# A change to a kernel

A Trainium2 kernel in Tile. Each change is traced through the code before it is run; then its result is given, and at the end why.

## The inputs

From the reference program:

~~~python
D_MODEL = 1024
BATCH = 1
SEQ = 1024
DEPTH = 1
N_MIXERS = 4
NORM_EPS = 1e-6
GLA_HEADS = 4
GLA_DK = D_MODEL // 2
GLA_DV = D_MODEL
GLA_RANK = 16
GLA_TAU = 16.0
GLA_CHUNK = 64
GLA_IN = 2 * GLA_DK + 2 * GLA_DV + GLA_RANK
RWKV_HEAD = 64
RWKV_HEADS = D_MODEL // RWKV_HEAD
RWKV_DECAY_RANK = 64
RWKV_A_RANK = 64
RWKV_GATE_RANK = 128
RWKV_GN_EPS = 64e-5
RWKV_SHIFT_MIXES = 6
SB_HEADS = 16
SB_HEAD_DIM = D_MODEL // SB_HEADS
SB_BLOCK = 128
ML_HEADS = 4
ML_DK = D_MODEL // 2
ML_DV = D_MODEL
ML_CHUNK = 64
ML_IN = 2 * ML_DK + 2 * ML_DV + 2 * ML_HEADS
FFN_DIM = 2816
CONV_WIDTH = 3
kernel_name = "hybrid_gla_rwkv7_stickbreak_mlstm_trunk"
~~~

The reference program's inputs, by name, type and shape:

~~~text
x: float32 [1, 1024, 1024]
l0_norm1: float32 [1024]
l0_gla_w_in: float32 [1024, 3088]
l0_gla_w_alpha_up: float32 [16, 512]
l0_gla_b_alpha: float32 [512]
l0_gla_out_norm: float32 [1024]
l0_gla_w_out: float32 [1024, 1024]
l0_norm2: float32 [1024]
l0_ffn_w_up: float32 [1024, 5632]
l0_ffn_conv_w: float32 [3, 5632]
l0_ffn_conv_b: float32 [5632]
l0_ffn_w_down: float32 [2816, 1024]
l1_norm1: float32 [1024]
l1_rwkv_mu: float32 [6, 1024]
l1_rwkv_w_rkv: float32 [3, 1024, 1024]
l1_rwkv_w0: float32 [1024]
l1_rwkv_w1: float32 [1024, 64]
l1_rwkv_w2: float32 [64, 1024]
l1_rwkv_a0: float32 [1024]
l1_rwkv_a1: float32 [1024, 64]
l1_rwkv_a2: float32 [64, 1024]
l1_rwkv_g1: float32 [1024, 128]
l1_rwkv_g2: float32 [128, 1024]
l1_rwkv_k_k: float32 [1024]
l1_rwkv_k_a: float32 [1024]
l1_rwkv_r_k: float32 [1024]
l1_rwkv_gn_g: float32 [1024]
l1_rwkv_gn_b: float32 [1024]
l1_rwkv_w_out: float32 [1024, 1024]
l1_norm2: float32 [1024]
l1_ffn_w_up: float32 [1024, 5632]
l1_ffn_conv_w: float32 [3, 5632]
l1_ffn_conv_b: float32 [5632]
l1_ffn_w_down: float32 [2816, 1024]
l2_norm1: float32 [1024]
l2_sb_w_qkv: float32 [1024, 3072]
l2_sb_w_out: float32 [1024, 1024]
l2_norm2: float32 [1024]
l2_ffn_w_up: float32 [1024, 5632]
l2_ffn_conv_w: float32 [3, 5632]
l2_ffn_conv_b: float32 [5632]
l2_ffn_w_down: float32 [2816, 1024]
l3_norm1: float32 [1024]
l3_ml_w_in: float32 [1024, 3080]
l3_ml_b_if: float32 [8]
l3_ml_out_norm: float32 [1024]
l3_ml_w_out: float32 [1024, 1024]
l3_norm2: float32 [1024]
l3_ffn_w_up: float32 [1024, 5632]
l3_ffn_conv_w: float32 [3, 5632]
l3_ffn_conv_b: float32 [5632]
l3_ffn_w_down: float32 [2816, 1024]
final_norm: float32 [1024]
~~~

## The kernel

This version passes the check below. Parts that the changes do not touch are left out, as marked.

~~~python
from contextlib import ExitStack, nullcontext
import concourse.bass as bass
import concourse.tile as tile
from concourse import mybir
from concourse._compat import with_exitstack
F32 = mybir.dt.float32
F32R = mybir.dt.float32r
I32 = mybir.dt.int32
AF = mybir.ActivationFunctionType
ALU = mybir.AluOpType
PSUM = bass.MemoryType.PSUM
P = 128
S = 1024
D = 1024
KT = D // P
H = 4
DK = 128
DV = 256
RANK = 16
VA = 256 + 2 * RANK
TAU = 16.0
FF = 2816
NF = FF // P
EPS = 1e-6
NG = S // P
N_WARM = 8
RAW = 4
Y_POOL = (1, 3, 5)
Y_DVE = (6,)
SQ_HP = 5
Q1_A = 2
Q1_B = 3
HALF = 512
U_QK = 0
U_V = U_QK + 2 * H
U_R = U_V + 2 * H
U_O = U_R + 8
U_F = U_O + 8
N_UNITS = U_F + 3 * NF
POOL_SPLIT = {U_F, U_F + 1, U_F + 2, U_F + 3, U_F + 4, U_F + 5}
V_N1 = 0
V_BA = V_N1 + KT
V_CW = V_BA + H
V_CB = V_CW + 6 * NF
N_VEC = V_CB + 2 * NF
@with_exitstack
def gla_convffn_kernel(
    ctx: ExitStack,
    tc: tile.TileContext,
    xT: bass.AP,
# ... lines 51 to 54 left out
    vec: bass.AP,
    bcs: bass.AP,
    cst: bass.AP,
    out: bass.AP,
):
    nc = tc.nc
    const = ctx.enter_context(tc.tile_pool(name="const", bufs=1))
    big = ctx.enter_context(tc.tile_pool(name="big", bufs=1))
    wp = ctx.enter_context(tc.tile_pool(name="wp", bufs=1))
    dram = ctx.enter_context(tc.tile_pool(name="dram", bufs=1, space=bass.MemoryType.DRAM))
    T = big.tile([P, 12, 4, HALF], F32R, name="T")
    def load_unit(i):
        raw = wp.tile([P, 1024], F32, name="raw", tag="raw", bufs=RAW)
        nc.sync.dma_start(out=raw, in_=w[i])
        return raw
    def split_unit(raw, eng):
        hi = wp.tile([P, 1024], F32R, name="whi", tag="whi", bufs=5)
        lo = wp.tile([P, 1024], F32R, name="wlo", tag="wlo", bufs=5)
        nc.scalar.copy(out=hi, in_=raw)
        eng.tensor_tensor(out=lo, in0=raw, in1=hi.bitcast(F32), op=ALU.subtract)
        return hi, lo
    def unit(i):
        return split_unit(load_unit(i), nc.gpsimd if i in POOL_SPLIT else nc.vector)
    def mm3(outs, ah, al, bh, bl, start, stop):
        n = len(outs)
        for j in range(n):
            nc.tensor.matmul(out=outs[j], lhsT=ah, rhs=bh[j], start=start, stop=False)
        for j in range(n):
            nc.tensor.matmul(out=outs[j], lhsT=ah, rhs=bl[j], start=False, stop=False)
        for j in range(n):
            nc.tensor.matmul(out=outs[j], lhsT=al, rhs=bh[j], start=False, stop=stop)
    def hid(half, kt, hl):
        return half * 4 + (kt // 4) * 2 + hl
    n1_sb = const.tile([P, KT], F32, name="n1_sb")
    vec_sb = const.tile([P, N_VEC], F32, name="vec_sb")
    ident = const.tile([P, P], F32, name="ident")
    mask = const.tile([P, P], F32, name="mask")
    ones = const.tile([P, P], F32, name="ones")
    mhalf = const.tile([P, 8], F32, name="mhalf")
    nc.gpsimd.memset(ones, 1.0)
    nc.gpsimd.memset(mhalf, -0.5)
    ones_r = const.tile([P, P], F32R, name="ones_r")
    warm = const.tile([P, 1], F32, name="warm")
    nc.scalar.activation(out=warm, in_=ones[:, 0:1], func=AF.Exp)
    nc.scalar.copy(out=ones_r, in_=ones)
    ss_o = const.tile([P, H * NG], F32, name="ss_o")
    rstd_o = const.tile([P, H * NG], F32, name="rstd_o")
    ss_2 = const.tile([P, NG], F32, name="ss_2")
    rstd_2 = const.tile([P, NG], F32, name="rstd_2")
    rstd_1 = const.tile([P, NG], F32, name="rstd_1")
    def rsqrt(dst, ss, n):
        k = ss.shape[-1]
        nc.gpsimd.tensor_scalar(out=dst, in0=ss, scalar1=1.0 / n, scalar2=EPS, op0=ALU.mult, op1=ALU.add)
        nc.gpsimd.tensor_tensor(out=dst, in0=dst, in1=mhalf[:, 0:k], op=ALU.pow)
    o_dram = dram.tile([P, NG, D], F32, name="o_dram")
    gla_stack = ExitStack()
    ps_stack = ExitStack()
    pa_stack = ExitStack()
    pa = [ctx.enter_context(tc.tile_pool(name="pa0", bufs=1, space=PSUM)),
          pa_stack.enter_context(tc.tile_pool(name="pa1", bufs=1, space=PSUM, side="right"))]
    sm = ps_stack.enter_context(tc.tile_pool(name="sm", bufs=4, space=PSUM))
    gb = gla_stack.enter_context(tc.tile_pool(name="gb", bufs=1))
    early = ExitStack()
    def mm_psum(i, shape, name):
        return pa[i].tile(shape, F32, name=name, tag=f"mm{i}")
    g1 = early.enter_context(tc.tile_pool(name="g1", bufs=1, side="right"))
    rstd_bc = g1.tile([P, S], F32, name="rstd_bc")
    ast = g1.tile([P, S], F32R, name="ast")
    ust = g1.tile([P, 4 * P], F32R, name="ust")
    sqsum = g1.tile([P, S], F32, name="sqsum", tag="tmp1")
    def tmp2():
        return g1.tile([P, S], F32, name="tmp2", tag="tmp2")
    w_ps = sm.tile([P, P], F32, name="w_ps", tag="sm")
    for _ in range(N_WARM):
        nc.tensor.matmul(out=w_ps, lhsT=ones, rhs=ones, start=True, stop=True)
    q_ps = mm_psum(0, [P, S], "q_ps")
    k_ps = mm_psum(1, [P, S], "k_ps")
    for kt in range(KT):
        i_hi, i_lo = hid(0, kt, 0), hid(0, kt, 1)
        gain = n1_sb[:, kt:kt + 1]
        if kt == 0:
            raw = g1.tile([P, S], F32, name="raw0", tag="q_f")
            nc.sync.dma_start(out=raw[:, 0:HALF], in_=xT[kt, :, 0:HALF])
            nc.sync.dma_start(out=n1_sb, in_=vec[:, V_N1:V_N1 + KT])
            wr = [wp.tile([P, 1024], F32, name="raw", tag="raw", bufs=RAW) for _ in range(2)]
            wh = [wp.tile([P, 1024], F32R, name="whi", tag="whi", bufs=5) for _ in range(2)]
            wl = [wp.tile([P, 1024], F32R, name="wlo", tag="wlo", bufs=5) for _ in range(2)]
# ... lines 142 to 145 left out
        else:
            if kt == 2:
                raw = g1.tile([P, S], F32, name="raw2", tag="k_f")
            else:
                raw = wp.tile([P, S], F32, name="raw", tag="raw", bufs=RAW)
# ... lines 151 to 172 left out
        with tc.high_priority() if kt >= SQ_HP else nullcontext():
            if kt == 0:
                nc.scalar.activation(out=sqsum, in_=raw, func=AF.Square)
            else:
                sq = g1.tile([P, S], F32, name="sq", tag="tmp2" if kt % 2 else "q_f")
# ... lines 178 to 180 left out
        for ps, whi, wlo in ((q_ps, wh[0], wl[0]), (k_ps, wh[1], wl[1])):
# ... lines 182 to 188 left out
    war = g1.tile([P, KT, RANK], F32, name="war")
# ... lines 190 to 193 left out
    nc.scalar.copy(out=wva[:, :, DV:DV + RANK], in_=war)
    nc.vector.tensor_tensor(out=wva[:, :, DV + RANK:VA], in0=war, in1=wva[:, :, DV:DV + RANK].bitcast(F32),
                            op=ALU.subtract)
    for j in range(2):
        raw = load_unit(U_V + j).rearrange("p (k c) -> p k c", c=DV)
        hi = wva[:, 4 * j:4 * j + 4, 0:DV]
        lo = wp.tile([P, 4, DV], F32R, name="wlo", tag="wlo", bufs=5)
        nc.scalar.copy(out=hi, in_=raw)
# ... lines 202 to 205 left out
    def evac_qk(q_ps, k_ps):
        q_f = g1.tile([P, S], F32, name="q_f")
        k_f = g1.tile([P, S], F32, name="k_f")
        nc.vector.scalar_tensor_tensor(out=q_f, in0=q_ps, scalar=DK ** -0.5, in1=rstd_bc,
                                       op0=ALU.mult, op1=ALU.mult)
        nc.vector.tensor_tensor(out=k_f, in0=k_ps, in1=rstd_bc, op=ALU.mult)
        return q_f, k_f
    vhi = T[:, 8, :, :].rearrange("p a (b c) -> p (a b) c", c=DV)
    vlo = T[:, 9, :, :].rearrange("p a (b c) -> p (a b) c", c=DV)
    a32 = g1.tile([P, NG, 2 * RANK], F32, name="a32")
    def v_evac(tok, v_ps):
        rs = rstd_1[:, tok:tok + 1]
        nc.scalar.activation(out=vhi[:, tok, :], in_=v_ps, func=AF.Copy, scale=rs)
        nc.vector.scalar_tensor_tensor(out=vlo[:, tok, :], in0=v_ps, scalar=rs,
                                       in1=vhi[:, tok, :].bitcast(F32), op0=ALU.mult, op1=ALU.subtract)
    def va_mm(tok):
        ps = sm.tile([P, HALF], F32, name="va_ps", tag="sm")
        cs = slice((tok % 4) * P, (tok % 4) * P + P)
        for kt in range(KT):
            xh, xl = (T[:, hid(tok // 4, kt, i), kt % 4, cs] for i in range(2))
            nc.tensor.matmul(out=ps[:, 0:VA], lhsT=xh, rhs=wva[:, kt, :], start=kt == 0, stop=False)
            nc.tensor.matmul(out=ps[:, 0:DV], lhsT=xh, rhs=wvl[kt // 4][:, kt % 4, :], start=False, stop=False)
            nc.tensor.matmul(out=ps[:, 0:DV + RANK], lhsT=xl, rhs=wva[:, kt, 0:DV + RANK], start=False,
                             stop=kt == KT - 1)
        return ps
    def va_evac(tok, ps):
        v_evac(tok, ps[:, 0:DV])
        nc.scalar.activation(out=a32[:, tok, :], in_=ps[:, DV:VA], func=AF.Copy, scale=rstd_1[:, tok:tok + 1])
    ss_1 = const.tile([P, NG], F32, name="ss_1")
    ET = mybir.EngineType
    with tc.manual_schedule(engines={ET.PE, ET.Activation, ET.DVE}):
        st_ps = sm.tile([P, NG], F32, name="st_ps", tag="sm")
# ... lines 238 to 240 left out
        nc.scalar.copy(out=ss_1, in_=st_ps)
        rsqrt(rstd_1, ss_1, D)
        va_ps = [va_mm(tok) for tok in range(3)]
        rhl = [const.tile([P, NG], F32R, name=f"rhl{i}") for i in range(2)]
        nc.vector.tensor_copy(out=rhl[0], in_=rstd_1)
        nc.vector.tensor_tensor(out=rhl[1], in0=rstd_1, in1=rhl[0].bitcast(F32), op=ALU.subtract)
        diag = [g1.tile([P, S], F32R, name=f"diag{i}", tag=f"tmp{i + 1}") for i in range(2)]
# ... lines 248 to 252 left out
        for n in range(2):
            b_ps = sm.tile([P, HALF], F32, name="b_ps", tag="sm")
# ... lines 255 to 262 left out
    for tok in (2, 3):
        va_evac(tok, va_ps[tok])
    for tok in range(4, NG):
        va_evac(tok, va_mm(tok))
    uraw = g1.tile([P, 4 * P], F32, name="uraw", tag="tmp2")
    nc.sync.dma_start(out=uraw, in_=wau)
    nc.scalar.copy(out=ust, in_=uraw)
    nc.vector.tensor_tensor(out=ust[32:64, :], in0=uraw[32:64, :], in1=ust[32:64, :].bitcast(F32),
                            op=ALU.subtract)
    arep = g1.tile([P, NG, P], F32, name="arep", tag="tmp1")
    nc.gpsimd.memset(arep, 0.0)
    nc.vector.tensor_tensor(out=arep.rearrange("p g (r c) -> p g r c", c=32)[:, :, 0:3, 0:RANK],
                            in0=a32[:, :, 0:RANK].unsqueeze(2).broadcast_to([P, NG, 3, RANK]),
                            in1=a32[:, :, RANK:].unsqueeze(2).broadcast_to([P, NG, 3, RANK]), op=ALU.add)
    def qk_mm(ps, ww, kts):
        for kt in kts:
            ks = slice(kt * P, kt * P + P)
            mm3([ps[:, 0:HALF], ps[:, HALF:S]], ww[0][:, ks], ww[1][:, ks],
                [T[:, hid(n, kt, 0), kt % 4, :] for n in range(2)],
                [T[:, hid(n, kt, 1), kt % 4, :] for n in range(2)],
                kt == 0, kt == KT - 1)
    def z_mm(h, n):
        z_ps = sm.tile([P, HALF], F32, name="z_ps", tag="sm")
        z_i = nc.tensor.matmul(out=z_ps, lhsT=ust[:, h * P:(h + 1) * P], rhs=ast[:, n * HALF:(n + 1) * HALF],
                               start=True, stop=True)
        return z_ps, z_i
    w_q1 = unit(U_QK + 2)
    ps_q1 = mm_psum(0, [P, S], "qk_ps")
    with tc.manual_schedule(engines={ET.PE}):
        qk_mm(ps_q1, w_q1, range(0, Q1_A))
        for n in range(2):
            at_ps = sm.tile([P, 4, P], F32, name="at_ps", tag="sm")
# ... lines 295 to 302 left out
    for i in range(2):
        t = gb.tile([P, P], F32, name=f"sc_f{i}")
        nc.gpsimd.memset(t, 0.0)
        sc_f.append(t)
    kT = gb.tile([P, 2, NG, P], F32R, name="kT")
    sc_n = 0
    for h in range(H):
# ... lines 310 to 322 left out
        t1 = g1.tile([P, S], F32, name="t1", tag="tmp1")
# ... lines 324 to 338 left out
        cg = gb.tile([P, NG], F32, name="cg", bufs=2)
# ... lines 340 to 352 left out
        for f, hi, lo in ((q_f, qhi, qlo), (k_f, khi, klo)):
            nc.scalar.copy(out=hi, in_=f)
            nc.vector.tensor_tensor(out=lo, in0=f, in1=hi.bitcast(F32), op=ALU.subtract)
        for q4 in range(2):
            kt_ps = sm.tile([P, 4, P], F32, name="kt_ps", tag="sm")
# ... lines 358 to 379 left out
        def scores(g):
            nonlocal sc_n
            gs = slice(g * P, (g + 1) * P)
            s_ps = sm.tile([P, P], F32, name="s_ps", tag="sm")
# ... lines 384 to 387 left out
            sch = gb.tile([P, P], F32R, name="sch", bufs=2)
            scl = gb.tile([P, P], F32R, name="scl", bufs=2)
# ... lines 390 to 392 left out
        def state(g, U):
            u_ps = sm.tile([P, DV], F32, name="u_ps", tag="sm")
            mm3([u_ps], kT[:, 0, g, :], kT[:, 1, g, :], [vhi[:, g, :]], [vlo[:, g, :]], True, True)
            Un = gb.tile([P, DV], F32, name="U", tag="U", bufs=2)
# ... lines 397 to 402 left out
            shi = gb.tile([P, DV], F32R, name="shi", bufs=2)
            slo = gb.tile([P, DV], F32R, name="slo", bufs=2)
# ... lines 405 to 409 left out
        st = (None, None, None)
        o_sb = None
        for g in range(NG):
            gs = slice(g * P, (g + 1) * P)
            stn = state(g, st[0]) if g < NG - 1 else None
            scn = scores(g + 1) if g < NG - 1 else None
            o_ps = sm.tile([P, DV], F32, name="o_ps", tag="sm")
            mm3([o_ps], sc[0], sc[1], [vhi[:, g, :]], [vlo[:, g, :]], True, g == 0)
            if g > 0:
                mm3([o_ps], qhi[:, gs], qlo[:, gs], [st[1]], [st[2]], False, True)
            if g % 2 == 0:
                o_sb = gb.tile([P, 2, DV], F32, name="o_sb", bufs=2)
            nc.vector.tensor_copy(out=o_sb[:, g % 2, :], in_=o_ps)
            junk = gb.tile([P, DV], F32, name="junk")
            nc.scalar.activation(out=junk, in_=o_ps, func=AF.Square,
                                 accum_out=ss_o[:, h * NG + g:h * NG + g + 1])
            if g % 2 == 1:
                nc.gpsimd.dma_start(out=o_dram[:, g - 1:g + 1, h * DV:(h + 1) * DV], in_=o_sb)
            sc, st = scn, stn
        rsqrt(rstd_o[:, h * NG:(h + 1) * NG], ss_o[:, h * NG:(h + 1) * NG], DV)
    pa_stack.close()
    rst = ExitStack()
    pr = rst.enter_context(tc.tile_pool(name="pr", bufs=2, space=PSUM, side="right"))
    rp = rst.enter_context(tc.tile_pool(name="rp", bufs=2, side="right"))
    onb = rp.tile([P, D], F32, name="nbc", tag="nbc", bufs=1)
    nc.gpsimd.dma_start(out=onb, in_=bcs[0])
    gla_stack.close()
    x2p = ctx.enter_context(tc.tile_pool(name="x2p", bufs=1))
    x2 = x2p.tile([P, NG, D], F32, name="x2")
    def gidx(c, half):
        return (8 + 2 * half) if c == 0 else 2 * half
    for c in range(2):
        wr = [unit(U_R + 4 * c + j) for j in range(4)]
        for tok in range(NG):
            ps = pr.tile([P, HALF], F32, name="r_ps", tag="r")
            half, cs = tok // 4, slice((tok % 4) * P, (tok % 4) * P + P)
            for kt in range(KT):
                whi, wlo = wr[kt // 2]
                wc = slice((kt % 2) * HALF, (kt % 2 + 1) * HALF)
                mm3([ps], T[:, hid(half, kt, 0), kt % 4, cs], T[:, hid(half, kt, 1), kt % 4, cs],
                    [whi[:, wc]], [wlo[:, wc]], kt == 0, kt == KT - 1)
            og = rp.tile([P, HALF], F32, name="og", bufs=3)
            nc.gpsimd.dma_start(out=og, in_=o_dram[:, tok, c * HALF:(c + 1) * HALF])
            nc.gpsimd.tensor_tensor(out=og, in0=og, in1=onb[:, c * HALF:(c + 1) * HALF], op=ALU.mult)
            sr = rp.tile([P, HALF], F32, name="sr", tag="h2")
            nc.scalar.activation(out=sr, in_=ps, func=AF.Silu, scale=rstd_1[:, tok:tok + 1])
            for hh in range(2):
                col = (2 * c + hh) * NG + tok
                hs = slice(hh * DV, (hh + 1) * DV)
                nc.vector.scalar_tensor_tensor(out=og[:, hs], in0=og[:, hs], scalar=rstd_o[:, col:col + 1],
                                               in1=sr[:, hs], op0=ALU.mult, op1=ALU.mult)
            gt_ps = sm.tile([P, 4, P], F32, name="gt_ps", tag="sm")
            for vt in range(4):
                nc.tensor.transpose(out=gt_ps[:, vt, :], in_=og[:, vt * P:(vt + 1) * P], identity=ident)
            gi = gidx(c, half)
            nc.scalar.copy(out=T[:, gi, :, cs], in_=gt_ps)
            nc.vector.tensor_tensor(out=T[:, gi + 1, :, cs], in0=gt_ps, in1=T[:, gi, :, cs].bitcast(F32),
                                    op=ALU.subtract)
            if c == 1 and tok % 2:
                nc.gpsimd.dma_start(out=x2[:, tok - 1:tok + 1, :],
                                    in_=xt[(tok - 1) * P:(tok + 1) * P, :].rearrange("(a p) d -> p a d", p=P))
    n2b = rp.tile([P, D], F32, name="nbc", tag="nbc", bufs=1)
    nc.gpsimd.dma_start(out=n2b, in_=bcs[1])
    for n in range(2):
        wo = [unit(U_O + 4 * n + j) for j in range(4)]
        ns = slice(n * HALF, (n + 1) * HALF)
        for tok in range(NG):
            ps = pr.tile([P, HALF], F32, name="o_ps2", tag="r")
            half, cs = tok // 4, slice((tok % 4) * P, (tok % 4) * P + P)
            for vt in range(KT):
                whi, wlo = wo[vt // 2]
                wc = slice((vt % 2) * HALF, (vt % 2 + 1) * HALF)
                gi = gidx(vt // 4, half)
                mm3([ps], T[:, gi, vt % 4, cs], T[:, gi + 1, vt % 4, cs],
                    [whi[:, wc]], [wlo[:, wc]], vt == 0, vt == KT - 1)
            nc.vector.tensor_tensor(out=x2[:, tok, ns], in0=ps, in1=x2[:, tok, ns], op=ALU.add)
            if n == 0:
                continue
            h2 = rp.tile([P, D], F32, name="h2", tag="h2")
            nc.scalar.activation(out=h2, in_=x2[:, tok, :], func=AF.Square, accum_out=ss_2[:, tok:tok + 1])
            rsqrt(rstd_2[:, tok:tok + 1], ss_2[:, tok:tok + 1], D)
            nc.vector.scalar_tensor_tensor(out=h2, in0=x2[:, tok, :], scalar=rstd_2[:, tok:tok + 1], in1=n2b,
                                           op0=ALU.mult, op1=ALU.mult)
            for qd in range(2):
                t_ps = sm.tile([P, 4, P], F32, name="t_ps", tag="sm")
                for dt in range(4):
                    dd = qd * 4 + dt
                    nc.tensor.transpose(out=t_ps[:, dt, :], in_=h2[:, dd * P:(dd + 1) * P], identity=ident)
                hi = 4 + half * 4 + qd * 2
                nc.scalar.copy(out=T[:, hi, :, cs], in_=t_ps)
                nc.vector.tensor_tensor(out=T[:, hi + 1, :, cs], in0=t_ps, in1=T[:, hi, :, cs].bitcast(F32),
                                        op=ALU.subtract)
    rst.close()
    ps_stack.close()
    fp = ctx.enter_context(tc.tile_pool(name="fp", bufs=1))
    pf = [ctx.enter_context(tc.tile_pool(name="pf0", bufs=1, space=PSUM, side="right")),
          ctx.enter_context(tc.tile_pool(name="pf1", bufs=2, space=PSUM))]
    fnb = fp.tile([P, D], F32, name="fnb")
    nc.gpsimd.dma_start(out=fnb, in_=bcs[2])
    ps_n = 0
    def psum(name):
        nonlocal ps_n
        i = ps_n % 4
        ps_n += 1
        if i == 0:
            return mm_psum(0, [P, S], name)
        return pf[i > 1].tile([P, S], F32, name=name, tag=f"f{i > 1}")
    def up_proj(f):
        ww = [unit(U_F + 3 * f + j) for j in range(2)]
        ps = [psum("u_ps2") for _ in range(2)]
        order = [(0, [0, 1]), (1, [0, 1])] if f > 0 else [(0, [0]), (1, [0]), (0, [1]), (1, [1])]
        for j, ns in order:
            whi, wlo = ww[j]
            for kt in range(KT):
                ks = slice(kt * P, kt * P + P)
                idx = [4 + 4 * n + (kt // 4) * 2 for n in ns]
                mm3([ps[j][:, n * HALF:(n + 1) * HALF] for n in ns], whi[:, ks], wlo[:, ks],
                    [T[:, i, kt % 4, :] for i in idx], [T[:, i + 1, kt % 4, :] for i in idx],
                    kt == 0, kt == KT - 1)
        return ps
    def conv(f, j, ps):
        ft = f + j * NF
        c = fp.tile([P, S], F32, name="cv", tag="cv", bufs=3)
        cw = [vec_sb[:, V_CW + 3 * ft + i:V_CW + 3 * ft + i + 1] for i in range(3)]
        nc.scalar.activation(out=c, in_=ps, func=AF.Identity, scale=cw[2], bias=vec_sb[:, V_CB + ft:V_CB + ft + 1])
        nc.vector.scalar_tensor_tensor(out=c[:, 1:S], in0=ps[:, 0:S - 1], scalar=cw[1], in1=c[:, 1:S],
                                       op0=ALU.mult, op1=ALU.add)
        nc.vector.scalar_tensor_tensor(out=c[:, 2:S], in0=ps[:, 0:S - 2], scalar=cw[0], in1=c[:, 2:S],
                                       op0=ALU.mult, op1=ALU.add)
        return c
    def down_mm(pair, wd, tok, outs, cols):
        ts = slice(tok * P, (tok + 1) * P)
        for i, f in enumerate(pair):
            ah = T[:, f % 4, 0:2, :].rearrange("p a t -> p (a t)")[:, ts]
            al = T[:, f % 4, 2:4, :].rearrange("p a t -> p (a t)")[:, ts]
            whi, wlo = wd[i]
            mm3(outs, ah, al, [whi[:, c] for c in cols], [wlo[:, c] for c in cols], i == 0, i == len(pair) - 1)
    def down(pair, last):
        wd = [unit(U_F + 3 * f + 2) for f in pair]
        for tok in range(NG):
            if last and tok == NG - 1:
                down_end(pair, wd, tok)
                return
            ps = psum("d_ps")
            cols = [slice(0, HALF), slice(HALF, S)]
            down_mm(pair, wd, tok, [ps[:, c] for c in cols], cols)
            nc.vector.tensor_tensor(out=x2[:, tok, :], in0=ps, in1=x2[:, tok, :], op=ALU.add)
            if not last:
                continue
            y = y_tile(tok)
            rs = rstd_2[:, tok:tok + 1]
            nc.scalar.activation(out=ps, in_=x2[:, tok, :], func=AF.Square, accum_out=ss_2[:, tok:tok + 1])
            rsqrt(rs, ss_2[:, tok:tok + 1], D)
            eng = nc.gpsimd if tok in Y_POOL else nc.vector
            eng.tensor_tensor(out=y, in0=x2[:, tok, :], in1=fnb, op=ALU.mult)
            if tok in Y_DVE:
                nc.vector.tensor_scalar(out=y, in0=y, scalar1=rs, scalar2=None, op0=ALU.mult)
            else:
                nc.scalar.activation(out=y, in_=y, func=AF.Copy, scale=rs)
            nc.sync.dma_start(out=out[tok * P:(tok + 1) * P, :], in_=y)
    def y_tile(tok):
        if tok % 2:
            return fp.tile([P, S], F32, name="y", tag="cv", bufs=3)
        return wp.tile([P, S], F32, name="y", tag="raw", bufs=RAW)
    def down_end(pair, wd, tok):
        cols = [slice(0, HALF), slice(HALF, HALF + 256), slice(HALF + 256, S)]
        y = y_tile(tok)
        rs = rstd_2[:, tok:tok + 1]
        part = const.tile([P, 4], F32, name="part")
        outs = [psum("d_ps")[:, 0:c.stop - c.start] for c in cols]
        for n, c in enumerate(cols):
            down_mm(pair, wd, tok, [outs[n]], [c])
            nc.vector.tensor_tensor(out=x2[:, tok, c], in0=outs[n], in1=x2[:, tok, c], op=ALU.add)
            nc.scalar.activation(out=y[:, c], in_=x2[:, tok, c], func=AF.Square, accum_out=part[:, n:n + 1])
            nc.vector.tensor_tensor(out=x2[:, tok, c], in0=x2[:, tok, c], in1=fnb[:, c], op=ALU.mult)
        nc.gpsimd.tensor_tensor(out=part[:, 0:1], in0=part[:, 0:1], in1=part[:, 1:2], op=ALU.add)
        nc.gpsimd.tensor_scalar(out=part[:, 0:1], in0=part[:, 0:1], scalar1=1.0 / D, scalar2=EPS,
                                op0=ALU.mult, op1=ALU.add)
        nc.gpsimd.tensor_scalar(out=rs, in0=part[:, 2:3], scalar1=1.0 / D, scalar2=part[:, 0:1],
                                op0=ALU.mult, op1=ALU.add)
        nc.gpsimd.tensor_tensor(out=rs, in0=rs, in1=mhalf[:, 0:1], op=ALU.pow)
        for c in (slice(0, HALF), slice(HALF, S)):
            nc.vector.tensor_scalar(out=y[:, c], in0=x2[:, tok, c], scalar1=rs, scalar2=None, op0=ALU.mult)
            nc.sync.dma_start(out=out[tok * P:(tok + 1) * P, c], in_=y[:, c])
    for f in range(NF):
        pg, pu = up_proj(f)
        cg_ = conv(f, 0, pg)
        nc.scalar.activation(out=cg_, in_=cg_, func=AF.Silu)
        cu = conv(f, 1, pu)
        nc.vector.tensor_tensor(out=cg_, in0=cg_, in1=cu, op=ALU.mult)
        hi, lo = T[:, f % 4, 0:2, :], T[:, f % 4, 2:4, :]
        cv = cg_.rearrange("p (a t) -> p a t", a=2)
        nc.scalar.copy(out=hi, in_=cv)
        nc.vector.tensor_tensor(out=lo, in0=cv, in1=hi.bitcast(F32), op=ALU.subtract)
        if f % 2 == 1 and f >= 3:
            down((f - 3, f - 2), False)
    down((NF - 2, NF - 1), True)
_INS = ["xT", "xt", "w", "wa", "wau", "vec", "bcs", "cst"]
def _pack(inputs):
    import numpy as np
    f = {k: np.asarray(v) for k, v in inputs.items()}
    x = f["x"][0]
    wi = f["l0_gla_w_in"]
    w = np.zeros((N_UNITS, P, 1024), np.float32)
    def cols(m, a, n):
        k = m.shape[0] // P
        return m[:, a:a + n].reshape(k, P, n).transpose(1, 0, 2)
    for h in range(H):
        w[U_QK + 2 * h] = cols(wi, h * DK, DK).reshape(P, 1024)
        w[U_QK + 2 * h + 1] = cols(wi, 512 + h * DK, DK).reshape(P, 1024)
        w[U_V + 2 * h:U_V + 2 * h + 2] = cols(wi, 1024 + h * DV, DV).reshape(P, 2, 1024).transpose(1, 0, 2)
    wau = np.zeros((P, 4 * P), np.float32)
    for r in range(0, P, 32):
        wau[r:r + RANK] = f["l0_gla_w_alpha_up"]
    for c in range(2):
        w[U_R + 4 * c:U_R + 4 * c + 4] = cols(wi, 2048 + c * HALF, HALF).reshape(P, 4, 1024).transpose(1, 0, 2)
        w[U_O + 4 * c:U_O + 4 * c + 4] = (
            cols(f["l0_gla_w_out"], c * HALF, HALF).reshape(P, 4, 1024).transpose(1, 0, 2))
    up, dn = f["l0_ffn_w_up"], f["l0_ffn_w_down"]
    for i in range(NF):
        w[U_F + 3 * i] = cols(up, i * P, P).reshape(P, 1024)
        w[U_F + 3 * i + 1] = cols(up, FF + i * P, P).reshape(P, 1024)
        w[U_F + 3 * i + 2] = dn[i * P:(i + 1) * P]
    vec = np.concatenate([
        f["l0_norm1"].reshape(KT, P).T,
        f["l0_gla_b_alpha"].reshape(H, P).T,
        f["l0_ffn_conv_w"].reshape(3, 2 * NF, P).transpose(2, 1, 0).reshape(P, 6 * NF),
        f["l0_ffn_conv_b"].reshape(2 * NF, P).T,
    ], axis=1)
    bcs = np.stack([np.broadcast_to(f[k], (P, D)) for k in ("l0_gla_out_norm", "l0_norm2", "final_norm")])
    cst = np.stack([np.eye(P, dtype=np.float32), np.triu(np.ones((P, P), np.float32))])
    return dict(xT=x.T.reshape(KT, P, S), xt=x, w=w, wa=cols(wi, 3072, RANK).reshape(P, KT * RANK), wau=wau, vec=vec, bcs=bcs, cst=cst)
def kernel(**inputs):
# ... lines 643 to 650 left out
    for name in _INS:
        a = _np.ascontiguousarray(packed[name])
        arrays[f"in_{name}_dram"] = a
        args.append(nc.dram_tensor(f"in_{name}_dram", a.shape, _mybir.dt.from_np(a.dtype), kind="ExternalInput").ap())
    o = nc.dram_tensor("out_0_dram", (S, D), _mybir.dt.float32, kind="ExternalOutput").ap()
# ... lines 656 to 660 left out
~~~

## The check

Each version is built for the chip and then run in the instruction-level simulator with its race detector on. The run must end, and the outputs must be finite and agree with the reference within bounds. A version can fail by a data race, a semaphore race, a deadlock, NaN or inf, wrong values, a read of memory that it has not written, or a refusal by the build. The simulator fills memory that was never written with NaN and refuses most reads of bytes that still belong to an earlier tile. Tile gives a tile its slot at its first write; tiles of one tag take their slots in the order in which the code first writes them, while other ready work may be reordered; a deadlock over slots is found when the kernel is built.

## Change 1, to the kernel above

~~~diff
--- before.py
+++ after.py
@@ -24,6 +24,7 @@
 EPS = 1e-6
 NG = S // P
 N_WARM = 8
+NPLAIN = 2
 RAW = 4
 Y_POOL = (1, 3, 5)
 Y_DVE = (6,)
@@ -59,8 +60,9 @@
 ):
     nc = tc.nc
     const = ctx.enter_context(tc.tile_pool(name="const", bufs=1))
-    big = ctx.enter_context(tc.tile_pool(name="big", bufs=1))
     wp = ctx.enter_context(tc.tile_pool(name="wp", bufs=1))
+    big_stack = ExitStack()
+    big = big_stack.enter_context(tc.tile_pool(name="big", bufs=1))
     dram = ctx.enter_context(tc.tile_pool(name="dram", bufs=1, space=bass.MemoryType.DRAM))
     T = big.tile([P, 12, 4, HALF], F32R, name="T")
     def load_unit(i):
@@ -107,12 +109,14 @@
         nc.gpsimd.tensor_scalar(out=dst, in0=ss, scalar1=1.0 / n, scalar2=EPS, op0=ALU.mult, op1=ALU.add)
         nc.gpsimd.tensor_tensor(out=dst, in0=dst, in1=mhalf[:, 0:k], op=ALU.pow)
     o_dram = dram.tile([P, NG, D], F32, name="o_dram")
+    x2_dram = dram.tile([P, NG, D], F32, name="x2_dram")
+    h_dram = dram.tile([P, NF, S], F32, name="h_dram")
     gla_stack = ExitStack()
     ps_stack = ExitStack()
     pa_stack = ExitStack()
-    pa = [ctx.enter_context(tc.tile_pool(name="pa0", bufs=1, space=PSUM)),
+    sm = ps_stack.enter_context(tc.tile_pool(name="sm", bufs=4, space=PSUM))
+    pa = [pa_stack.enter_context(tc.tile_pool(name="pa0", bufs=1, space=PSUM)),
           pa_stack.enter_context(tc.tile_pool(name="pa1", bufs=1, space=PSUM, side="right"))]
-    sm = ps_stack.enter_context(tc.tile_pool(name="sm", bufs=4, space=PSUM))
     gb = gla_stack.enter_context(tc.tile_pool(name="gb", bufs=1))
     early = ExitStack()
     def mm_psum(i, shape, name):
@@ -434,7 +438,8 @@
     onb = rp.tile([P, D], F32, name="nbc", tag="nbc", bufs=1)
     nc.gpsimd.dma_start(out=onb, in_=bcs[0])
     gla_stack.close()
-    x2p = ctx.enter_context(tc.tile_pool(name="x2p", bufs=1))
+    x2_stack = ExitStack()
+    x2p = x2_stack.enter_context(tc.tile_pool(name="x2p", bufs=1))
     x2 = x2p.tile([P, NG, D], F32, name="x2")
     def gidx(c, half):
         return (8 + 2 * half) if c == 0 else 2 * half
@@ -485,6 +490,7 @@
             nc.vector.tensor_tensor(out=x2[:, tok, ns], in0=ps, in1=x2[:, tok, ns], op=ALU.add)
             if n == 0:
                 continue
+            nc.sync.dma_start(out=x2_dram[:, tok, :], in_=x2[:, tok, :])
             h2 = rp.tile([P, D], F32, name="h2", tag="h2")
             nc.scalar.activation(out=h2, in_=x2[:, tok, :], func=AF.Square, accum_out=ss_2[:, tok:tok + 1])
             rsqrt(rstd_2[:, tok:tok + 1], ss_2[:, tok:tok + 1], D)
@@ -501,109 +507,306 @@
                                         op=ALU.subtract)
     rst.close()
     ps_stack.close()
-    fp = ctx.enter_context(tc.tile_pool(name="fp", bufs=1))
-    pf = [ctx.enter_context(tc.tile_pool(name="pf0", bufs=1, space=PSUM, side="right")),
-          ctx.enter_context(tc.tile_pool(name="pf1", bufs=2, space=PSUM))]
-    fnb = fp.tile([P, D], F32, name="fnb")
-    nc.gpsimd.dma_start(out=fnb, in_=bcs[2])
-    ps_n = 0
-    def psum(name):
-        nonlocal ps_n
-        i = ps_n % 4
-        ps_n += 1
-        if i == 0:
-            return mm_psum(0, [P, S], name)
-        return pf[i > 1].tile([P, S], F32, name=name, tag=f"f{i > 1}")
-    def up_proj(f):
-        ww = [unit(U_F + 3 * f + j) for j in range(2)]
-        ps = [psum("u_ps2") for _ in range(2)]
-        order = [(0, [0, 1]), (1, [0, 1])] if f > 0 else [(0, [0]), (1, [0]), (0, [1]), (1, [1])]
-        for j, ns in order:
-            whi, wlo = ww[j]
-            for kt in range(KT):
-                ks = slice(kt * P, kt * P + P)
-                idx = [4 + 4 * n + (kt // 4) * 2 for n in ns]
-                mm3([ps[j][:, n * HALF:(n + 1) * HALF] for n in ns], whi[:, ks], wlo[:, ks],
-                    [T[:, i, kt % 4, :] for i in idx], [T[:, i + 1, kt % 4, :] for i in idx],
-                    kt == 0, kt == KT - 1)
-        return ps
-    def conv(f, j, ps):
+    x2_stack.close()
+    pf = ctx.enter_context(tc.tile_pool(name="pf", bufs=1, space=PSUM, reuse_waits="tile"))
+    up_stack = ExitStack()
+    up = up_stack.enter_context(tc.tile_pool(name="up", bufs=1, reuse_waits="tile"))
+    def bank(name):
+        return pf.tile([P, HALF], F32, name=name, tag="pf", bufs=8)
+    H0, H1 = slice(0, HALF), slice(HALF, S)
+    T2 = up.tile([P, 2, 4, HALF], F32R, name="T2")
+    ncw = const.tile([P, 3 * NF], F32, name="ncw")
+    nc.vector.tensor_scalar(out=ncw, in0=vec_sb[:, V_CW + 3 * NF:V_CW + 6 * NF], scalar1=-1.0, scalar2=None,
+                            op0=ALU.mult)
+    def xop(i):
+        return T[:, i], T[:, i + 1]
+    X11, X21, X12, X22 = xop(4), xop(6), xop(8), xop(10)
+    XT1, XT3, XT4, XT2 = xop(0), xop(2), xop(8), (T2[:, 0], T2[:, 1])
+    def y_tile(name):
+        return up.tile([P, S], F32, name=name, tag="y", bufs=4)
+    def cv_tile(name):
+        return up.tile([P, S], F32, name=name, tag="cv", bufs=3)
+    def sum_tile(name):
+        return up.tile([P, S], F32, name=name, tag="su", bufs=2)
+    def split(dst_hi, dst_lo, src, sign=1.0):
+        if sign == 1.0:
+            nc.scalar.copy(out=dst_hi, in_=src)
+            nc.vector.tensor_tensor(out=dst_lo, in0=src, in1=dst_hi.bitcast(F32), op=ALU.subtract)
+        else:
+            nc.scalar.activation(out=dst_hi, in_=src, func=AF.Copy, scale=sign)
+            nc.vector.scalar_tensor_tensor(out=dst_lo, in0=src, scalar=sign, in1=dst_hi.bitcast(F32),
+                                           op0=ALU.mult, op1=ALU.subtract)
+    def hilo():
+        return (wp.tile([P, S], F32R, name="whi", tag="whi", bufs=5),
+                wp.tile([P, S], F32R, name="wlo", tag="wlo", bufs=5))
+    def pool_add(out, a, b, op=ALU.add):
+        nc.gpsimd.tensor_tensor(out=out, in0=a, in1=b, op=op)
+    def prod(out, w, half, x, start):
+        whi, wlo = w
+        xh, xl = x
+        for kt in range(4):
+            ks = slice(half * HALF + kt * P, half * HALF + (kt + 1) * P)
+            for j, (a, b) in enumerate(((whi, xh), (whi, xl), (wlo, xh))):
+                nc.tensor.matmul(out=out, lhsT=a[:, ks], rhs=b[:, kt, :], start=start and kt == 0 and j == 0,
+                                 stop=kt == 3 and j == 2, skip_group_check=True)
+    def conv(f, j, y):
         ft = f + j * NF
-        c = fp.tile([P, S], F32, name="cv", tag="cv", bufs=3)
-        cw = [vec_sb[:, V_CW + 3 * ft + i:V_CW + 3 * ft + i + 1] for i in range(3)]
-        nc.scalar.activation(out=c, in_=ps, func=AF.Identity, scale=cw[2], bias=vec_sb[:, V_CB + ft:V_CB + ft + 1])
-        nc.vector.scalar_tensor_tensor(out=c[:, 1:S], in0=ps[:, 0:S - 1], scalar=cw[1], in1=c[:, 1:S],
+        c = cv_tile("cv")
+        cwt = ncw[:, 3 * f:3 * f + 3] if j and f >= NPLAIN else vec_sb[:, V_CW + 3 * ft:V_CW + 3 * ft + 3]
+        cw = [cwt[:, i:i + 1] for i in range(3)]
+        nc.scalar.activation(out=c, in_=y, func=AF.Identity, scale=cw[2], bias=vec_sb[:, V_CB + ft:V_CB + ft + 1])
+        nc.vector.scalar_tensor_tensor(out=c[:, 1:S], in0=y[:, 0:S - 1], scalar=cw[1], in1=c[:, 1:S],
                                        op0=ALU.mult, op1=ALU.add)
-        nc.vector.scalar_tensor_tensor(out=c[:, 2:S], in0=ps[:, 0:S - 2], scalar=cw[0], in1=c[:, 2:S],
+        nc.vector.scalar_tensor_tensor(out=c[:, 2:S], in0=y[:, 0:S - 2], scalar=cw[0], in1=c[:, 2:S],
                                        op0=ALU.mult, op1=ALU.add)
         return c
-    def down_mm(pair, wd, tok, outs, cols):
-        ts = slice(tok * P, (tok + 1) * P)
-        for i, f in enumerate(pair):
-            ah = T[:, f % 4, 0:2, :].rearrange("p a t -> p (a t)")[:, ts]
-            al = T[:, f % 4, 2:4, :].rearrange("p a t -> p (a t)")[:, ts]
-            whi, wlo = wd[i]
-            mm3(outs, ah, al, [whi[:, c] for c in cols], [wlo[:, c] for c in cols], i == 0, i == len(pair) - 1)
-    def down(pair, last):
-        wd = [unit(U_F + 3 * f + 2) for f in pair]
-        for tok in range(NG):
-            if last and tok == NG - 1:
-                down_end(pair, wd, tok)
-                return
-            ps = psum("d_ps")
-            cols = [slice(0, HALF), slice(HALF, S)]
-            down_mm(pair, wd, tok, [ps[:, c] for c in cols], cols)
-            nc.vector.tensor_tensor(out=x2[:, tok, :], in0=ps, in1=x2[:, tok, :], op=ALU.add)
-            if not last:
-                continue
-            y = y_tile(tok)
-            rs = rstd_2[:, tok:tok + 1]
-            nc.scalar.activation(out=ps, in_=x2[:, tok, :], func=AF.Square, accum_out=ss_2[:, tok:tok + 1])
-            rsqrt(rs, ss_2[:, tok:tok + 1], D)
-            eng = nc.gpsimd if tok in Y_POOL else nc.vector
-            eng.tensor_tensor(out=y, in0=x2[:, tok, :], in1=fnb, op=ALU.mult)
-            if tok in Y_DVE:
-                nc.vector.tensor_scalar(out=y, in0=y, scalar1=rs, scalar2=None, op0=ALU.mult)
+    def gate(f, cg_, cu):
+        nc.scalar.activation(out=cg_, in_=cg_, func=AF.Silu)
+        nc.vector.tensor_tensor(out=cg_, in0=cg_, in1=cu, op=ALU.mult)
+        nc.sync.dma_start(out=h_dram[:, f, :], in_=cg_)
+    def plain_mm(f):
+        ww = [unit(U_F + 3 * f + j) for j in range(2)]
+        ps = [[bank("u_ps") for _ in range(2)] for _ in range(2)]
+        last = f == NPLAIN - 1
+        for n in ((1, 0) if last else (0, 1)):
+            for j in range(2):
+                for kh in range(2):
+                    prod(ps[j][n], ww[j], kh, ((X11, X21), (X12, X22))[n][kh], kh == 0)
+        return ps
+    def plain_end(f, ps):
+        c = []
+        for j in range(2):
+            y = y_tile("y")
+            for n in range(2):
+                nc.scalar.copy(out=y[:, n * HALF:(n + 1) * HALF], in_=ps[j][n])
+            c.append(conv(f, j, y))
+        gate(f, *c)
+    def w_prep(f):
+        rg, ru = load_unit(U_F + 3 * f), load_unit(U_F + 3 * f + 1)
+        g1 = hilo()
+        split(g1[0], g1[1], rg)
+        s12, s34 = sum_tile("s12"), sum_tile("s34")
+        pool_add(s12[:, H0], ru[:, H0], ru[:, H1])
+        pool_add(s12[:, H1], s12[:, H0], rg[:, H0])
+        g2 = hilo()
+        split(g2[0], g2[1], s12)
+        pool_add(s34[:, H0], rg[:, H0], ru[:, H0])
+        pool_add(s34[:, H1], s12[:, H1], rg[:, H1])
+        g3 = hilo()
+        split(g3[0], g3[1], s34)
+        g4 = hilo()
+        split(g4[0][:, H0], g4[1][:, H0], ru[:, H1])
+        return g1, g2, g3, g4
+    with tc.manual_schedule(engines={ET.PE}):
+        ps0 = plain_mm(0)
+        plain_end(0, ps0)
+        t4 = []
+        for kt in range(4):
+            ra, rb = cv_tile("ra"), cv_tile("rb")
+            for r, i in ((ra, 4), (rb, 6)):
+                pool_add(r.rearrange("p (a t) -> p a t", a=2), T[:, i:i + 5:4, kt, :].bitcast(F32),
+                         T[:, i + 1:i + 6:4, kt, :].bitcast(F32))
+            t13, t24 = sum_tile("t13"), y_tile("t24")
+            nc.vector.tensor_tensor(out=t13[:, H0], in0=ra[:, H0], in1=ra[:, H1], op=ALU.subtract)
+            nc.vector.tensor_tensor(out=t13[:, H1], in0=rb[:, H1], in1=ra[:, H1], op=ALU.subtract)
+            nc.vector.scalar_tensor_tensor(out=t24[:, H0], in0=t13[:, H1], scalar=-1.0, in1=ra[:, H0],
+                                           op0=ALU.mult, op1=ALU.subtract)
+            nc.vector.scalar_tensor_tensor(out=t24[:, H1], in0=t24[:, H0], scalar=-1.0, in1=rb[:, H0],
+                                           op0=ALU.mult, op1=ALU.subtract)
+            split(T[:, 0:3:2, kt, :], T[:, 1:4:2, kt, :], t13.rearrange("p (a t) -> p a t", a=2))
+            split(T2[:, 0, kt, :], T2[:, 1, kt, :], t24[:, H0])
+            t4.append(t24)
+        for f in range(1, NPLAIN):
+            psf = plain_mm(f)
+            if f == NPLAIN - 1:
+                for kt in range(4):
+                    split(XT4[0][:, kt, :], XT4[1][:, kt, :], t4[kt][:, H1])
+            plain_end(f, psf)
+        def finish_products(st):
+            f, xb, zb, wf, yg, yu = st
+            g1, g2, g3, g4 = wf
+            def p4():
+                prod(xb, g4, 0, XT4, False)
+                nc.scalar.copy(out=yu[:, H0], in_=xb)
+            def q3():
+                prod(zb, g3, 1, X22, False)
+                nc.vector.tensor_tensor(out=yg[:, H1], in0=zb, in1=yg[:, H1], op=ALU.add)
+                cu = conv(f, 1, yu)
+                gate(f, conv(f, 0, yg), cu)
+            return p4, q3
+        prev = None
+        for f in range(NPLAIN, NF + 1):
+            p4, q3 = finish_products(prev) if prev else (lambda: None, lambda: None)
+            if f == NF:
+                p4()
+                q3()
+                break
+            wf = w_prep(f)
+            g1, g2, g3, g4 = wf
+            xb, zb, yb = bank("xb"), bank("zb"), bank("yb")
+            yg, yu = y_tile("yg"), y_tile("yu")
+            prod(xb, g1, 0, X11, True)
+            nc.scalar.copy(out=yg[:, H0], in_=xb)
+            p4()
+            prod(zb, g2, 0, XT1, True)
+            q3()
+            prod(xb, g2, 1, XT2, False)
+            nc.scalar.copy(out=yg[:, H1], in_=xb)
+            prod(yb, g1, 1, X21, True)
+            nc.vector.tensor_tensor(out=yg[:, H0], in0=yb, in1=yg[:, H0], op=ALU.add)
+            prod(xb, g3, 0, XT3, False)
+            nc.scalar.copy(out=yu[:, H1], in_=xb)
+            nc.vector.tensor_tensor(out=yu[:, H1], in0=zb, in1=yu[:, H1], op=ALU.add)
+            prev = (f, xb, zb, wf, yg, yu)
+    up_stack.close()
+    big_stack.close()
+    dn = ctx.enter_context(tc.tile_pool(name="dn", bufs=1, reuse_waits="tile"))
+    NP2 = NF // 2
+    hA = dn.tile([P, NP2, S], F32, name="hA")
+    ch = dn.tile([P, NP2, S], F32, name="ch")
+    x2 = dn.tile([P, NG, D], F32, name="x2")
+    fnb = dn.tile([P, D], F32, name="fnb")
+    part = const.tile([P, NG], F32, name="part")
+    def raw_tile(name):
+        return wp.tile([P, S], F32, name=name, tag="raw", bufs=RAW)
+    def rh_tile(name):
+        return dn.tile([P, HALF], F32, name=name, tag="rh", bufs=6)
+    def wd(i):
+        return w[U_F + 3 * i + 2]
+    def ld(dst, src):
+        nc.sync.dma_start(out=dst, in_=src)
+        return dst
+    def q1_prep(i):
+        r = raw_tile("ab")
+        ld(r[:, H0], h_dram[:, i, H0])
+        ld(r[:, H1], wd(i)[:, H0])
+        g = hilo()
+        split(g[0], g[1], r)
+        return g
+    def p5_prep(i):
+        ld(hA[:, i, :], h_dram[:, i, :])
+        a22 = ld(rh_tile("a22"), h_dram[:, NP2 + i, H1])
+        b = ld(raw_tile("b1"), wd(i))
+        c = ch[:, i, :]
+        nc.vector.tensor_tensor(out=c[:, H0], in0=hA[:, i, H1], in1=a22, op=ALU.add)
+        pool_add(c[:, H1], b[:, H0], b[:, H1], ALU.subtract)
+        g = hilo()
+        split(g[0], g[1], c)
+        return g
+    def p6_prep(i):
+        b22 = ld(rh_tile("b22"), wd(NP2 + i)[:, H1])
+        c = ch[:, i, :]
+        nc.vector.tensor_tensor(out=c[:, H0], in0=c[:, H0], in1=hA[:, i, H0], op=ALU.add)
+        pool_add(c[:, H1], c[:, H1], b22)
+        g = hilo()
+        split(g[0][:, H0], g[1][:, H0], c[:, H0])
+        split(g[0][:, H1], g[1][:, H1], c[:, H1], -1.0)
+        return g
+    def q3_prep(i):
+        b22 = ld(rh_tile("b22"), wd(NP2 + i)[:, H1])
+        a12 = ld(rh_tile("a12"), h_dram[:, NP2 + i, H0])
+        c = ch[:, i, :]
+        nc.vector.tensor_tensor(out=c[:, H0], in0=c[:, H0], in1=a12, op=ALU.add)
+        g = hilo()
+        split(g[0][:, H0], g[1][:, H0], c[:, H0])
+        split(g[0][:, H1], g[1][:, H1], b22)
+        return g
+    def q7_prep(i):
+        b12 = ld(rh_tile("b12"), wd(i)[:, H1])
+        b22 = ld(rh_tile("b22"), wd(NP2 + i)[:, H1])
+        r = raw_tile("s3")
+        nc.vector.tensor_tensor(out=r[:, H0], in0=hA[:, i, H0], in1=hA[:, i, H1], op=ALU.add)
+        pool_add(r[:, H1], b22, b12, ALU.subtract)
+        g = hilo()
+        split(g[0], g[1], r)
+        return g
+    def q2_prep(i):
+        r = raw_tile("ab")
+        ld(r[:, H0], h_dram[:, NP2 + i, H0])
+        ld(r[:, H1], wd(NP2 + i)[:, H0])
+        g = hilo()
+        split(g[0], g[1], r)
+        return g
+    def p4_prep(i):
+        r = raw_tile("ab")
+        ld(r[:, H0], h_dram[:, NP2 + i, H1])
+        b21 = ld(rh_tile("b21"), wd(NP2 + i)[:, H0])
+        pool_add(r[:, H1], ch[:, i, H1], b21, ALU.subtract)
+        g = hilo()
+        split(g[0], g[1], r)
+        return g
+    def down_mm(out, g, t, start, stop):
+        ghi, glo = g
+        ts = slice(t * P, (t + 1) * P)
+        for j, (a, b) in enumerate(((ghi, ghi), (ghi, glo), (glo, ghi))):
+            nc.tensor.matmul(out=out, lhsT=a[:, ts], rhs=b[:, H1], start=start and j == 0, stop=stop and j == 2,
+                             skip_group_check=True)
+    def gemm(banks, prep, start, tail, done):
+        for i in range(NP2 - tail):
+            g = prep(i)
+            for t in range(4):
+                down_mm(banks[t], g, t, start and i == 0, tail == 0 and i == NP2 - 1)
+        last = [prep(i) for i in range(NP2 - tail, NP2)]
+        for t in range(4):
+            for k, g in enumerate(last):
+                down_mm(banks[t], g, t, False, k == tail - 1)
+            done(t, banks[t])
+    def acc(half, col, op):
+        def done(t, ps):
+            xs = x2[:, 4 * half + t, col]
+            if op == ALU.add:
+                nc.vector.tensor_tensor(out=xs, in0=ps, in1=xs, op=ALU.add)
             else:
-                nc.scalar.activation(out=y, in_=y, func=AF.Copy, scale=rs)
-            nc.sync.dma_start(out=out[tok * P:(tok + 1) * P, :], in_=y)
-    def y_tile(tok):
-        if tok % 2:
-            return fp.tile([P, S], F32, name="y", tag="cv", bufs=3)
-        return wp.tile([P, S], F32, name="y", tag="raw", bufs=RAW)
-    def down_end(pair, wd, tok):
-        cols = [slice(0, HALF), slice(HALF, HALF + 256), slice(HALF + 256, S)]
-        y = y_tile(tok)
+                nc.vector.scalar_tensor_tensor(out=xs, in0=ps, scalar=-1.0, in1=xs, op0=ALU.mult, op1=ALU.add)
+        return done
+    def sumsq(tok, col, dst):
+        junk = raw_tile("junk")
+        nc.scalar.activation(out=junk[:, col], in_=x2[:, tok, col], func=AF.Square, accum_out=dst)
+    def out_half0(t, ps):
+        acc(0, H0, ALU.add)(t, ps)
+        rs = rstd_2[:, t:t + 1]
+        sumsq(t, slice(0, S), ss_2[:, t:t + 1])
+        rsqrt(rs, ss_2[:, t:t + 1], D)
+        xs = x2[:, t, :]
+        nc.vector.scalar_tensor_tensor(out=xs, in0=xs, scalar=rs, in1=fnb, op0=ALU.mult, op1=ALU.mult)
+        nc.sync.dma_start(out=out[t * P:(t + 1) * P, :], in_=xs)
+    def mid_half1(t, ps):
+        acc(1, H1, ALU.subtract)(t, ps)
+        tok = 4 + t
+        sumsq(tok, H1, part[:, tok:tok + 1])
+        pool_add(x2[:, tok, H1], x2[:, tok, H1], fnb[:, H1], ALU.mult)
+        nc.gpsimd.tensor_scalar(out=part[:, tok:tok + 1], in0=part[:, tok:tok + 1], scalar1=1.0 / D, scalar2=EPS,
+                                op0=ALU.mult, op1=ALU.add)
+    def out_half1(t, ps):
+        acc(1, H0, ALU.subtract)(t, ps)
+        tok = 4 + t
         rs = rstd_2[:, tok:tok + 1]
-        part = const.tile([P, 4], F32, name="part")
-        outs = [psum("d_ps")[:, 0:c.stop - c.start] for c in cols]
-        for n, c in enumerate(cols):
-            down_mm(pair, wd, tok, [outs[n]], [c])
-            nc.vector.tensor_tensor(out=x2[:, tok, c], in0=outs[n], in1=x2[:, tok, c], op=ALU.add)
-            nc.scalar.activation(out=y[:, c], in_=x2[:, tok, c], func=AF.Square, accum_out=part[:, n:n + 1])
-            nc.vector.tensor_tensor(out=x2[:, tok, c], in0=x2[:, tok, c], in1=fnb[:, c], op=ALU.mult)
-        nc.gpsimd.tensor_tensor(out=part[:, 0:1], in0=part[:, 0:1], in1=part[:, 1:2], op=ALU.add)
-        nc.gpsimd.tensor_scalar(out=part[:, 0:1], in0=part[:, 0:1], scalar1=1.0 / D, scalar2=EPS,
-                                op0=ALU.mult, op1=ALU.add)
-        nc.gpsimd.tensor_scalar(out=rs, in0=part[:, 2:3], scalar1=1.0 / D, scalar2=part[:, 0:1],
+        sumsq(tok, H0, ss_2[:, tok:tok + 1])
+        nc.gpsimd.tensor_scalar(out=rs, in0=ss_2[:, tok:tok + 1], scalar1=1.0 / D, scalar2=part[:, tok:tok + 1],
                                 op0=ALU.mult, op1=ALU.add)
         nc.gpsimd.tensor_tensor(out=rs, in0=rs, in1=mhalf[:, 0:1], op=ALU.pow)
-        for c in (slice(0, HALF), slice(HALF, S)):
-            nc.vector.tensor_scalar(out=y[:, c], in0=x2[:, tok, c], scalar1=rs, scalar2=None, op0=ALU.mult)
-            nc.sync.dma_start(out=out[tok * P:(tok + 1) * P, c], in_=y[:, c])
-    for f in range(NF):
-        pg, pu = up_proj(f)
-        cg_ = conv(f, 0, pg)
-        nc.scalar.activation(out=cg_, in_=cg_, func=AF.Silu)
-        cu = conv(f, 1, pu)
-        nc.vector.tensor_tensor(out=cg_, in0=cg_, in1=cu, op=ALU.mult)
-        hi, lo = T[:, f % 4, 0:2, :], T[:, f % 4, 2:4, :]
-        cv = cg_.rearrange("p (a t) -> p a t", a=2)
-        nc.scalar.copy(out=hi, in_=cv)
-        nc.vector.tensor_tensor(out=lo, in0=cv, in1=hi.bitcast(F32), op=ALU.subtract)
-        if f % 2 == 1 and f >= 3:
-            down((f - 3, f - 2), False)
-    down((NF - 2, NF - 1), True)
+        xs = x2[:, tok, :]
+        nc.scalar.activation(out=xs[:, H1], in_=xs[:, H1], func=AF.Copy, scale=rs)
+        nc.vector.scalar_tensor_tensor(out=xs[:, H0], in0=xs[:, H0], scalar=rs, in1=fnb[:, H0],
+                                       op0=ALU.mult, op1=ALU.mult)
+        for c in (H1, H0):
+            nc.sync.dma_start(out=out[tok * P:(tok + 1) * P, c], in_=xs[:, c])
+    def nop_done(t, ps):
+        return None
+    with tc.manual_schedule(engines={ET.PE}):
+        bx = [bank("bx") for _ in range(4)]
+        gemm(bx, q1_prep, True, 0, acc(0, H0, ALU.add))
+        for tok in range(NG):
+            nc.sync.dma_start(out=x2[:, tok, :], in_=x2_dram[:, tok, :])
+        nc.sync.dma_start(out=fnb, in_=bcs[2])
+        bz = [bank("bz") for _ in range(4)]
+        gemm(bz, p5_prep, True, 0, acc(1, H1, ALU.subtract))
+        gemm(bx, p6_prep, False, 0, acc(0, H1, ALU.add))
+        gemm(bz, q3_prep, False, 0, acc(0, H1, ALU.add))
+        gemm(bx, q7_prep, False, 0, mid_half1)
+        by = [bank("by") for _ in range(4)]
+        gemm(by, q2_prep, True, 0, out_half0)
+        gemm(bx, p4_prep, False, 3, out_half1)
 _INS = ["xT", "xt", "w", "wa", "wau", "vec", "bcs", "cst"]
 def _pack(inputs):
     import numpy as np
~~~

### Trace

1. The diff, hunk by hunk.
 - `NPLAIN = 2` is a new constant.
 - `wp` now opens before `big`, and `big` goes onto `big_stack`, so `T` can be freed.
 - DRAM tiles `x2_dram` and `h_dram` are added. `sm` opens before `pa0`, and `pa0` moves to `pa_stack`.
 - `x2p` moves to `x2_stack`. In the `w_out` loop, each token row of `x2` is stored to `x2_dram`.
 - The FFN tail is replaced. Pool `pf` has eight one-bank slots. Pool `up` holds `T2`, `y` (4), `cv` (3) and `su` (2). The up projection uses a Strassen-like product form, with gated rows going to `h_dram`.
 - After `up_stack` and `big_stack` close, `dn` holds `hA`, `ch`, a new `x2`, `fnb` and `rh` (6). Seven `gemm` calls form the down projection.

2. PSUM nesting. `sm` takes 4 banks, `pa0` two and `pa1` two: 8. `pa_stack.close()` frees 4, and `pr` takes 2 on the right. After `rst.close()` and `ps_stack.close()` nothing is left, so `tag="pf", bufs=8` at 2 KiB each fills exactly 8 banks. No later line uses `mm_psum`.

3. SBUF in the up phase is close to the limit, so it is added in bytes per partition.
 - `wp`: raw 4×4096, whi 5×4096 and wlo 5×4096 = 57344.
 - `T`: 12×4×512×4 = 98304.
 - `up`: T2 16384 + y 16384 + cv 12288 + su 8192 = 53248.
 - Visible `const`, rounded to 32 bytes: n1 32, vec_sb 768, four [P, P] tiles 2048, mhalf 32, warm 32, ss_o and rstd_o 256, ss_2, rstd_2, rstd_1 and ss_1 128, rhl 64, ncw 288, part 32 = 3680.
 - The sum is 212576 against about 208 KiB, leaving a few hundred bytes. It fits on the printed tiles; left-out lines could add to `const`, and nothing printed shows that they do.
 - Down phase: `dn` is 45056 + 45056 + 32768 + 4096 + 12288 = 139264. With `wp` and `const` that is 200288, which fits.

4. Can the up loop deadlock on `whi`/`wlo`, with 5 slots and 4 pairs per f? Take trips f=2 and f=3. f=2 uses slots 0,1,2,3. For f=3, g1 takes slot 4; g2 takes slot 0 (g1 of f=2, last read by `prod(yb, g1, 1, X21, True)`); g3 takes slot 1, free after `prod(xb, g2, 1, XT2, False)`. Its g4 takes slot 2, which is g3 of f=2 and is last read in `q3()` during trip 3. PE reaches that `q3()` after needing only g1 and g2 of f=3 and the old g4. The new g4 is first needed by `p4` in trip 4. For f=4, g1 takes slot 3, the old g4, released by `p4()` in trip 3. No cycle forms, and ACT and DVE are not under the manual schedule.

5. Banks in the same loop: three per trip over eight slots. With both plain trips using all eight, f=2 gets banks 0,1,2, f=3 gets 3,4,5 and f=4 gets 6,7,0. Bank 0 (`xb` of f=2) is last read by the copy in `p4` of trip 3, before `yb` of trip 4. At f=22 the break runs `p4` and `q3` for f=21.

6. Operand rebuilding. `T[:, i:i+5:4, kt, :]` selects indices 4,8 and 6,10, the X blocks. XT1 and XT3 go to 0..3, which held the gated values for `w_out`, already consumed in code order. XT4 overwrites 8 and 9 (X12) only after `plain_mm(1)` in code, which runs n=1 first. The four `t24` tiles hold all four `y` slots until `split(XT4[0][:, kt, :], ...)` reads them, and that comes before the two `y` tiles of `plain_end(1, psf)`. That order closes it. GpSimd ops here read only SBUF, which meets its lack of PSUM access.

7. `x2_dram` is written for every token when n is 1, after both halves of `x2[:, tok, :]` are final: n=0 adds H0 and n=1 adds H1 just before the store. `h_dram[:, f, :]` is written by `gate` for f = 0..21. Both DRAM sources exist before the down phase.

8. Who writes the new `x2` before its first read? `x2 = dn.tile([P, NG, D], F32, name="x2")` rebinds the name. The old `x2` belongs to `x2_stack`, closed earlier, and no data carries across. The down phase starts:
 `gemm(bx, q1_prep, True, 0, acc(0, H0, ALU.add))`
 and only then
 `for tok in range(NG): nc.sync.dma_start(out=x2[:, tok, :], in_=x2_dram[:, tok, :])`.

9. Does that first `gemm` call its `done` at once? Here tail=0 and NP2=11. The first loop runs i=0..10; `last` is empty; then for t=0..3 the inner loop is empty and `done(t, banks[t])` runs. `done` from `acc(0, H0, ALU.add)` sets `xs = x2[:, t, H0]` and issues `nc.vector.tensor_tensor(out=xs, in0=ps, in1=xs, op=ALU.add)`. For t=0 that reads `x2[:, 0, 0:512]`, which nothing has written under that tile. This add is itself the first write, and it has `xs` as an input.

10. Could the scheduler move the load in front? Dependencies follow traced order. The load writes bytes that the earlier-traced add reads and writes, so the load is held behind the add for tokens 0..3. Only PE is in the manual schedule, and that freedom cannot reverse a tracked write-after-read. No other line writes `x2`: the preps in `q1_prep` write `raw`, `whi` and `wlo` only.

11. What is in those bytes? `dn` opens where `T` began, on the left after `wp`. `T` and then `up` covered 151552 bytes from there, and all of `dn` is 139264 bytes. So `x2` lies on bytes that held `T`, `T2` or the other `up` tiles, whatever the order inside `dn`. The simulator refuses most reads of bytes that still belong to an earlier tile. Were those bytes unowned and cleared, they would be NaN; either way it is an unwritten read.

12. A second consequence, if the read were let through: the DMA then overwrites `x2[:, 0:4, H0]` with the residual, so the Q1 product is dropped from that quadrant. `out_half0` adds only the Q2 product there. That would be wrong values, but it comes later.

13. Remaining down-phase places. `fnb` is loaded before `mid_half1` and `out_half0` use it. `ch` is written by `p5_prep` before `p6_prep` reads it. `bx`, `bz` and `by` need 4 + 4 + 4 banks over eight: `by` takes the slots of `bx` or `bz` by rotation. `bx` came first after the 8 plain and 60 loop banks, at slot 4, so `bx` is 4..7, `bz` 0..3 and `by` 4..7. But `bx` is used again in `gemm(bx, p4_prep, False, 3, out_half1)` after `by`.

14. That count needs checking for a slot deadlock: plain 8, loop 20×3 = 60, total 68; 68 mod 8 = 4. If slots go strictly by rotation, `by` would wait for `bx`, whose last use is behind `by` on PE. However, slots come from a free pool, and the four of `bz` are free after `gemm(bz, q3_prep, ...)`, so `by` takes those. With allocation from free slots no cycle forms, and the printed lines do not show strict rotation.

15. Weighing. The read in step 9 is certain on every schedule: four vector adds read `x2[:, t, H0]` before any write to those bytes. The lost product follows only after it. A build stop over `by` or over the narrow SBUF margin is possible but not shown. The forecast is a refused read of unwritten or foreign bytes at the first `acc` of the down phase.

Verdict before the run: it reads memory that it has not written, or goes out of bounds (chance of passing: 3 in 100).

### Result

The version read memory that it had not written, or went out of bounds.

~~~text
RuntimeError: Attempt to read data for sbuf tensor x2_7035 (id: 764) accessed memory that's potentially conflicting with
  - T_66 (line 67, id: 6)
~~~

## Trying a fix

Steps 8 to 11 found it. `x2_7035` (id 764) is the new `dn` tile read by the Q1 `acc`; `T_66` (line 67, id 6) is the earlier owner. The repair must make the `x2_dram` loads the first writes, so they move before that `gemm`.

~~~diff
--- before.py
+++ after.py
@@ -796,7 +796,7 @@
     with tc.manual_schedule(engines={ET.PE}):
         bx = [bank("bx") for _ in range(4)]
-        gemm(bx, q1_prep, True, 0, acc(0, H0, ALU.add))
         for tok in range(NG):
             nc.sync.dma_start(out=x2[:, tok, :], in_=x2_dram[:, tok, :])
+        gemm(bx, q1_prep, True, 0, acc(0, H0, ALU.add))
         nc.sync.dma_start(out=fnb, in_=bcs[2])
         bz = [bank("bz") for _ in range(4)]
~~~

All eight loads now write `x2` before any `acc` reads it, so the tile takes over from `T` by a write and the Q1 product lands on the residual instead of being overwritten. Tiles and byte totals are unchanged. The loads wait for the up phase, which needs nothing from them. Expanding the seven products gives all four quadrants correctly; a hidden race or slot fault later in the down phase remains the risk, and a pass is likely. Chance of passing: 86 in 100.

The patched version passed the check.

The run confirms that the first read of `x2` now follows its load; it was not run on a chip. The patch cures the fault: the order it adds is the one that the sum needs, and the Q1 product is kept. It gives up tracing the `x2` loads after the Q1 operand loads on `nc.sync`, and no part of the product form. The `fnb` load stays where it was, ahead of its readers.

## Why change 1 failed

The rule comes from the code: an accumulator must hold its base before the first add into it. In the kernel before the change, `x2` was filled from `xt` before its adds and kept to the end, so one tile carried the residual throughout.

A chip would be harmed, by the code (not run): the add uses stale bytes, and the load then overwrites `x2[:, 0:4, 0:512]`.

The trace in hindsight. Step 9 decided it, by following `tail` 0 to the immediate `done` calls; steps 8 and 10 supply the order of load and add, and step 11 the old owner. One placement is false: step 13 puts `by` on the slots of `bx`, which `gemm(bx, p4_prep, False, 3, out_half1)` still needs, so that placement would have been a deadlock at the build; step 14 corrects it. Step 10's "No other line writes `x2`" is too wide: later `acc` calls, `mid_half1` and the output functions write it too, but none is traced before the first add. Recounted: 212576 against about 208 KiB leaves a few hundred bytes; 139264 for `dn`; 8 + 60 banks.

The lost product of step 12 has the same cause, and the patched version does not have it. The open doubts over `by` waiting for `bx` (steps 13 and 14) and the narrow SBUF margin are settled by the patched version, which keeps those pools and the order of the banks. Step 3 took it that the left-out lines add nothing to `const`; the slot numbers in steps 4, 5 and 13 assumed rotation.

To carry over. When a change spills an accumulator to DRAM and reloads it into a new tile, check that the reload is traced before the first instruction that reads or adds into that tile, including one in a callback that an earlier call runs.
